# A change to a kernel

A Trainium2 kernel in Tile for eight cores. Each change is traced through the code before it is run; then its result is given, and at the end why.

## The inputs

From the reference program:

~~~python
D_MODEL = 1024
BATCH = 1
SEQ = 1024
DEPTH = 2
CHUNK = 64
N_MIXERS = 2
N_S5 = (DEPTH + 1) // 2
N_GLA = DEPTH // 2
S5_GROUP = 16
S5_GROUPS = D_MODEL // S5_GROUP
S5_STATE = 64
DT_MIN = 1e-3
DT_MAX = 1e-1
GLA_HEADS = 4
GLA_QK = D_MODEL // 2
GLA_DK = GLA_QK // GLA_HEADS
GLA_DV = D_MODEL // GLA_HEADS
GLA_GATE_RANK = 16
GLA_GATE_TAU = 16.0
GLA_IN = 2 * GLA_QK + D_MODEL + GLA_GATE_RANK + D_MODEL
D_FF = 4 * D_MODEL
EPS = 1e-6
kernel_name = "chunk_causal_s5_gla_hybrid"
~~~

The reference program's inputs, by name, type and shape, before any split over the cores:

~~~text
x: bfloat16 [1, 1024, 1024]
c: bfloat16 [1, 1024]
w_ada: bfloat16 [2, 1024, 6144]
b_ada: bfloat16 [2, 6144]
norm_mix: bfloat16 [2, 1024]
norm_mlp: bfloat16 [2, 1024]
s5_a_re: bfloat16 [1, 64, 64]
s5_a_im: bfloat16 [1, 64, 64]
s5_log_dt: bfloat16 [1, 64]
s5_b_re: bfloat16 [1, 64, 64, 16]
s5_b_im: bfloat16 [1, 64, 64, 16]
s5_c_re: bfloat16 [1, 64, 16, 64]
s5_c_im: bfloat16 [1, 64, 16, 64]
s5_d: bfloat16 [1, 1024]
s5_w_glu: bfloat16 [1, 1024, 2048]
gla_w_in: bfloat16 [1, 1024, 3088]
gla_w_gate2: bfloat16 [1, 16, 512]
gla_b_gate: bfloat16 [1, 512]
gla_g_norm: bfloat16 [1, 1024]
gla_w_out: bfloat16 [1, 1024, 1024]
w_ff1: bfloat16 [2, 1024, 4096]
w_ff2: bfloat16 [2, 4096, 1024]
norm_final: bfloat16 [1024]
~~~

## The kernel

This version passes the check below.

~~~python
import math
from contextlib import ExitStack
import numpy as np
import concourse.bass as bass
import concourse.tile as tile
from concourse import mybir
from concourse.kernels.custom_comms.mesh import tile_mesh_allgather_device, tile_mesh_alltoall_device
_R8 = ("core_a", "core_b", "hbm")
ALL = [list(range(8))]
BF = mybir.dt.bfloat16
F32 = mybir.dt.float32
ACT = mybir.ActivationFunctionType
OP = mybir.AluOpType
ET = mybir.EngineType
EPS = 1e-6
MAGIC = 12582912.0
TWO_PI = 6.2831845
def input_shard_spec():
    return {
        "s5_a_re": (None, _R8, None),
        "s5_a_im": (None, _R8, None),
        "s5_log_dt": (None, _R8),
        "s5_b_re": (None, _R8, None, None),
        "s5_b_im": (None, _R8, None, None),
        "s5_c_re": (None, _R8, None, None),
        "s5_c_im": (None, _R8, None, None),
        "s5_d": (None, _R8),
    }
def _const_tables():
    ident = np.eye(128, dtype=np.float32)
    rep = np.zeros((128, 128), np.float32)
    for g in range(8):
        for h in range(16):
            for s in range(8):
                rep[g * 16 + h, s * 16 + h] = 1.0
    maskg = np.zeros((128, 8), np.float32)
    for ch in range(128):
        maskg[ch, ch // 16] = 1.0
    mc = np.zeros((128, 16), np.float32)
    ms = np.zeros((128, 8), np.float32)
    for t in range(128):
        mc[t, t // 8] = 1.0
        ms[t, t % 8] = 1.0
    pw = np.array([7, 6, 5, 4, 3, 2, 1, 0, 1, 2, 3, 4, 5, 6, 7, 8], np.float32)
    cidx = np.arange(128, dtype=np.float32)
    cst = np.concatenate(
        [ident, rep, maskg, np.tile(pw, (128, 1)), np.tile(cidx, (128, 1)), mc, ms], axis=1
    ).astype(np.float32)
    seg = np.zeros((128, 128), np.float32)
    for j in range(8):
        for r in range(j + 1, 8):
            for c in range(16):
                seg[j * 16 + c, r * 16 + c] = 1.0
    seg = np.concatenate([seg, seg.T], axis=1).astype(np.float32)
    pm = np.zeros((8, 8), np.float32)
    for p in range(8):
        pm[p, p] = 1.0
    return cst, pm, seg
def kernel(tc: tile.TileContext, ins: dict, outs: list) -> None:
    nc = tc.nc
    cst_np, pm_np, seg_np = _const_tables()
    CW = cst_np.shape[1]
    cst_d = nc.inline_tensor(cst_np, name="cst_table")
    seg_d = nc.inline_tensor(seg_np, name="seg_table")
    pm_d = nc.inline_tensor(pm_np, name="pm_table")
    out = outs[0]
    with (
        tc.sbuf_pool(name="wp", bufs=1) as wp,
        tc.sbuf_pool(name="sb", bufs=1) as sb,
        tc.psum_pool(name="ps", bufs=1) as ps,
        ExitStack() as ctx,
        ExitStack() as sched,
    ):
        pid = nc.partition_id()
        def W():
            return wp.tile([128, 4096], BF, name="wchunk", tag="W", bufs=12)
        def PA(name="pa"):
            return ps.tile([128, 512], F32, name=name, tag="A", bufs=6)
        def PT(name="pt"):
            return ps.tile([128, 1024], BF, name=name, tag="T", bufs=2)
        KEEP = {"cst", "identb", "pv", "neghalf", "half", "segt", "moda", "xtb", "junkA", "zr", "csb", "modo", "modm", "modo1", "modm1", "moda1", "mods", "nfb", "gnb", "wg2", "wglr"}
        sched.enter_context(tc.manual_schedule(engines={ET.PE, ET.SP, ET.DVE, ET.Activation, ET.Pool}))
        phase = [ctx.enter_context(tc.sbuf_pool(name="s5p", bufs=1))]
        def T(shape, dt, name, tag=None, bufs=1):
            keep = name in KEEP or (name[:2] in ("A_", "rv", "ss", "rs") and name not in ("rsx", "ssx", "rsx1", "sst"))
            return (sb if keep else phase[0]).tile(shape, dt, name=name, tag=tag or name, bufs=bufs)
        x = ins["x"]
        xv = x.rearrange("b (c s) d -> c (b s) d", s=8)
        cst = T([128, CW], F32, "cst")
        prow1 = T([9, 128], BF, "prow1")
        prow2 = T([56, 128], BF, "prow2")
        arow = T([8, 2, 2, 64], BF, "arow")
        dtb = T([128, 8], BF, "dtb")
        BB = T([128, 3, 8, 16], BF, "BB")
        Craw = T([128, 2, 64], BF, "Craw")
        xo = T([128, 8, 128], BF, "xo")
        xtb = T([128, 1024], BF, "xtb")
        pmb = T([128, 8], F32, "pmb")
        bre = ins["s5_b_re"][0].rearrange("g p h -> p g h")
        bim = ins["s5_b_im"][0].rearrange("g p h -> p g h")
        def dup(a):
            return a.unsqueeze(1).broadcast_to([8, 2, 64])
        nc.scalar.dma_start(arow[:, 0], dup(ins["s5_a_re"][0]))
        nc.sync.dma_start(prow1[0:8, :], ins["c"].rearrange("a (k p) -> (a k) p", p=128))
        nc.scalar.dma_start(arow[:, 1], dup(ins["s5_a_im"][0]))
        nc.sync.dma_start(prow1[8:9, :], ins["s5_d"][0:1, :])
        nc.scalar.dma_start(dtb[:], ins["s5_log_dt"][0:1, :].broadcast_to([128, 8]))
        nc.sync.dma_start(cst[:], cst_d[:, :])
        nc.scalar.dma_start(Craw[:, 0, :], ins["s5_c_re"][0].rearrange("g h p -> (g h) p"))
        nc.sync.dma_start(BB[0:64, 0], bre)
        nc.scalar.dma_start(Craw[:, 1, :], ins["s5_c_im"][0].rearrange("g h p -> (g h) p"))
        nc.sync.dma_start(BB[64:128, 0], bim)
        nc.sync.dma_start(BB[0:64, 1], bim)
        nc.sync.dma_start(BB[64:128, 1], bre)
        nc.sync.dma_start(xtb[:], x[0, bass.ds(pid * 128, 128), :])
        ident32 = cst[:, 0:128]
        rep32 = cst[:, 128:256]
        maskg = cst[:, 256:264]
        pw = cst[:, 264:280]
        cidx = cst[:, 280:408]
        maskc = cst[:, 408:424]
        masks = cst[:, 424:432]
        big_dmas = []
        def sync_dep(d, on, why):
            tc.add_manual_dep(
                d.ins, on.ins.name,
                mybir.DependencyInfo(mybir.DependencyClass.Sync, mybir.DependencyReason.DATA),
                reason=why,
            )
        def big_dma(dst, src, hold=None):
            half = dst.shape[1] // 2
            for sl in (slice(0, half), slice(half, 2 * half)):
                d = nc.sync.dma_start(dst[:, sl], src[:, sl])
                if hold is not None:
                    sync_dep(d, hold, "a message goes first")
                    hold = None
                if len(big_dmas) >= 3:
                    sync_dep(d, big_dmas[-3], "bounded loads in flight")
                big_dmas.append(d)
        wada = []
        for l in range(2):
            for kh in range(2):
                t = W()
                wada.append(t)
                big_dma(
                    t[:, 0:3072].rearrange("p (ko c) -> p ko c", ko=4),
                    ins["w_ada"][l, kh * 512 : kh * 512 + 512, bass.ds(pid * 768, 768)].rearrange(
                        "(ko p) c -> p ko c", p=128
                    ),
                )
            if l == 0:
                nc.sync.dma_start(xo[:], xv[:, :, bass.ds(pid * 128, 128)])
        def load_cols(w2d, c0, hold=None):
            t = W()
            big_dma(
                t[:].rearrange("p (ko c) -> p ko c", ko=8),
                w2d[:, c0 : c0 + 512].rearrange("(ko p) c -> p ko c", p=128),
                hold,
            )
            return t[:].rearrange("p (ko c) -> p ko c", ko=8)
        def load_rows(w2d, r0):
            t = W()
            big_dma(
                t[:].rearrange("p (ko c) -> p ko c", ko=4),
                w2d[r0 : r0 + 512, :].rearrange("(ko p) c -> p ko c", p=128),
            )
            return t[:].rearrange("p (ko c) -> p ko c", ko=4)
        nfb = T([128, 1024], BF, "nfb")
        gnb = T([128, 1024], BF, "gnb")
        wg2 = T([16, 512], BF, "wg2")
        wglr = T([128, 8, 16], BF, "wglr")
        nc.sync.dma_start(wglr[:], ins["gla_w_in"][0, :, 2048:2064].rearrange("(ko p) c -> p ko c", p=128))
        nc.sync.dma_start(wg2[:], ins["gla_w_gate2"][0])
        segt = T([128, 256], F32, "segt")
        nc.sync.dma_start(segt[:], seg_d[:, :])
        seg, segT = segt[:, 0:128], segt[:, 128:256]
        nc.sync.dma_start(gnb[:], ins["gla_g_norm"][0:1, :].broadcast_to([128, 1024]))
        nc.sync.dma_start(nfb[:], ins["norm_final"][:].unsqueeze(0).broadcast_to([128, 1024]))
        neghalf = T([128, 8], F32, "neghalf")
        nc.vector.memset(neghalf[:], -0.5)
        halfpi = T([128, 1], F32, "halfpi")
        nc.vector.memset(halfpi[:], math.pi / 2)
        half = T([128, 1], F32, "half")
        nc.vector.memset(half[:], 0.5)
        E = T([128, 8, 15, 16], BF, "E")
        zc = T([128, 8, 129], BF, "zc")
        zs = T([128, 8, 129], BF, "zs")
        nc.vector.memset(E[:, :, 8:15, :], 0.0)
        nc.vector.memset(zc[:, :, 0:1], 0.0)
        nc.vector.memset(zs[:, :, 0:1], 0.0)
        nc.gpsimd.dma_start(prow2[0:16, :], ins["norm_mix"].rearrange("a (k p) -> (a k) p", p=128))
        for l in range(2):
            nc.gpsimd.dma_start(
                prow2[44 + 6 * l : 50 + 6 * l, :],
                ins["b_ada"][l, bass.ds(pid * 768, 768)].rearrange("(k p) -> k p", p=128),
            )
        nc.gpsimd.dma_start(pmb[:], pm_d[bass.ds(pid, 1), :].broadcast_to([128, 8]))
        nc.gpsimd.dma_start(prow2[16:32, :], ins["norm_mlp"].rearrange("a (k p) -> (a k) p", p=128))
        nc.gpsimd.dma_start(prow2[32:40, :], ins["gla_g_norm"].rearrange("a (k p) -> (a k) p", p=128))
        nc.gpsimd.dma_start(prow2[40:44, :], ins["gla_b_gate"].rearrange("a (k p) -> (a k) p", p=128))
        identb = T([128, 128], BF, "identb")
        nc.vector.tensor_copy(identb[:], ident32)
        junkA = T([128, 1024], BF, "junkA")
        def rstd_of(dst, parts, width):
            v = T([128, width], F32, "rv", bufs=2)
            if len(parts) == 2:
                nc.gpsimd.tensor_scalar(v[:], parts[0], parts[1], EPS, OP.add, OP.add)
            else:
                nc.gpsimd.tensor_scalar(v[:], parts[0], EPS, None, OP.add)
            nc.gpsimd.tensor_tensor(dst, v[:], neghalf[:, 0:width], OP.pow)
        pta = PT("a_ps")
        for i in range(2):
            nc.tensor.transpose(pta[:, i * 8 : i * 8 + 8], arow[:, i].rearrange("g r n -> g (r n)"), identb[0:8, 0:8])
        nc.tensor.transpose(pta[:, 16:25], prow1[:], identb[0:9, 0:9])
        dt = T([128, 8], F32, "dt")
        nc.scalar.activation(dt[:], dtb[:], ACT.Exp)
        aa = T([128, 2, 8], F32, "aa")
        nc.vector.tensor_copy(aa[:].rearrange("p i g -> p (i g)"), pta[:, 0:16])
        ar, ai = aa[:, 0, :], aa[:, 1, :]
        ard = T([128, 8], F32, "ard")
        nc.vector.tensor_tensor(ard[:], ar, dt[:], OP.mult)
        g16 = [128, 8, 16]
        pexp = T(g16, F32, "pexp")
        nc.vector.tensor_tensor(pexp[:], ard[:].unsqueeze(2).broadcast_to(g16), pw.unsqueeze(1).broadcast_to(g16), OP.mult)
        mag = T(g16, F32, "mag")
        nc.scalar.activation(mag[:], pexp[:], ACT.Exp)
        trn = T([128, 8], F32, "trn")
        nc.vector.scalar_tensor_tensor(trn[:], ai, 1.0 / (2.0 * math.pi), dt[:], OP.mult, OP.mult)
        def reduce_turns(dst, src, rnd):
            nc.vector.tensor_scalar(rnd, src, MAGIC, MAGIC, OP.add, OP.subtract)
            nc.vector.tensor_tensor(dst, src, rnd, OP.subtract)
        rnd8 = T([128, 8], F32, "rnd8")
        t0 = T([128, 8], F32, "t0")
        reduce_turns(t0[:], trn[:], rnd8[:])
        ptn = T(g16, F32, "ptn")
        rnd16 = T(g16, F32, "rnd16")
        nc.vector.tensor_tensor(ptn[:], t0[:].unsqueeze(2).broadcast_to(g16), pw.unsqueeze(1).broadcast_to(g16), OP.mult)
        ptr = T(g16, F32, "ptr")
        reduce_turns(ptr[:], ptn[:], rnd16[:])
        pv1 = T([128, 9], F32, "pv1")
        nc.vector.tensor_copy(pv1[:], pta[:, 16:25])
        cth = T([128, 8], F32, "cth")
        nc.scalar.activation(cth[:], pv1[:, 0:8], ACT.Tanh, scale=0.5)
        pab = T(g16, F32, "pab")
        nc.scalar.activation(pab[:], ptr[:], ACT.Abs)
        psin = T(g16, F32, "psin")
        nc.scalar.activation(psin[:], ptr[:], ACT.Sin, scale=TWO_PI)
        pcos = T(g16, F32, "pcos")
        nc.scalar.activation(pcos[:], pab[:], ACT.Sin, scale=-TWO_PI, bias=halfpi[:])
        iv = T([128, 4, 8], F32, "iv")
        nc.gpsimd.tensor_tensor(iv[:, 0], ar, ar, OP.mult)
        nc.gpsimd.tensor_tensor(iv[:, 1], ai, ai, OP.mult)
        nc.gpsimd.tensor_tensor(iv[:, 0], iv[:, 0], iv[:, 1], OP.add)
        Cab = T([128, 2, 128], BF, "Cab")
        nc.gpsimd.tensor_copy(Cab[:, 0, 0:64], Craw[:, 0, :])
        nc.gpsimd.tensor_scalar(Cab[:, 0, 64:128], Craw[:, 1, :], -1.0, None, OP.mult)
        nc.gpsimd.tensor_scalar(Cab[:, 1, 0:64], Craw[:, 1, :], -1.0, None, OP.mult)
        nc.gpsimd.tensor_scalar(Cab[:, 1, 64:128], Craw[:, 0, :], -1.0, None, OP.mult)
        nc.gpsimd.tensor_scalar(BB[0:64, 1], BB[0:64, 1], -1.0, None, OP.mult)
        nc.gpsimd.tensor_scalar(BB[:, 2], BB[:, 0], -1.0, None, OP.mult)
        gc = [128, 8, 128]
        ctn = T(gc, F32, "ctn")
        nc.vector.tensor_tensor(
            ctn[:], ptr[:, :, 15:16].broadcast_to(gc), cidx.unsqueeze(1).broadcast_to(gc), OP.mult
        )
        nc.vector.reciprocal(iv[:, 0], iv[:, 0])
        nc.vector.tensor_tensor(iv[:, 1], ar, iv[:, 0], OP.mult)
        nc.vector.tensor_tensor(iv[:, 2], ai, iv[:, 0], OP.mult)
        nc.vector.tensor_scalar(iv[:, 3], iv[:, 2], -1.0, None, OP.mult)
        c2 = T([128, 8], F32, "c2")
        nc.vector.tensor_scalar(c2[:], cth[:], 1.0, 0.5, OP.add, OP.mult)
        cs32 = T([128, 8], F32, "cs32")
        csb = T([128, 8, 2], BF, "csb")
        nc.vector.tensor_tensor(cs32[:], c2[:], pv1[:, 0:8], OP.mult)
        nc.vector.tensor_copy(csb[:, :, 0], cs32[:])
        nc.vector.tensor_tensor(csb[:, :, 1], cs32[:], csb[:, :, 0], OP.subtract)
        crn = T(gc, F32, "crn")
        ctr = T(gc, F32, "ctr")
        nc.vector.tensor_scalar(crn[:], ctn[:], MAGIC, MAGIC, OP.add, OP.subtract)
        ptc = PT("c_ps")
        for i in range(2):
            nc.tensor.transpose(ptc[:, i * 128 : i * 128 + 128], Cab[:, i, :], identb[:])
        ptt = PT("prowT_ps")
        nc.tensor.transpose(ptt[:, 8:64], prow2[:], identb[0:56, 0:56])
        CC = T([128, 3, 8, 16], BF, "CC")
        nc.scalar.copy(CC[:, 0:2].rearrange("p i g h -> p (i g h)"), ptc[:, 0:256])
        nc.scalar.mul(CC[:, 2].rearrange("p g h -> p (g h)"), ptc[:, 0:128], -1.0)
        Cn = CC[:, 0]
        ssx = T([128, 1], F32, "ssx")
        nc.scalar.activation(junkA[:], xtb[:], ACT.Square, scale=1.0 / 32.0, accum_out=ssx[:])
        Lr = T(g16, F32, "Lr")
        nc.vector.tensor_tensor(Lr[:], mag[:], pcos[:], OP.mult)
        Li = T(g16, F32, "Li")
        nc.vector.tensor_tensor(Li[:], mag[:], psin[:], OP.mult)
        fm = T([128, 3, 8], F32, "fm")
        nc.vector.tensor_scalar(
            fm[:, 0:3:2, :], Lr[:, :, 8].unsqueeze(1).broadcast_to([128, 2, 8]), -1.0, None, OP.add
        )
        nc.vector.tensor_copy(fm[:, 1, :], Li[:, :, 8])
        f1 = T([128, 2, 8], F32, "f1")
        f2 = T([128, 2, 8], F32, "f2")
        ff = T([128, 2, 8], F32, "ff")
        nc.vector.tensor_tensor(f1[:], fm[:, 0:2], iv[:, 1:2, :].broadcast_to([128, 2, 8]), OP.mult)
        nc.vector.tensor_tensor(f2[:], fm[:, 1:3], iv[:, 2:4, :], OP.mult)
        nc.vector.tensor_tensor(ff[:], f1[:], f2[:], OP.add)
        b2 = [128, 2, 8, 16]
        Bb = T(b2, F32, "Bb")
        bt = T(b2, F32, "bt")
        nc.vector.tensor_tensor(Bb[:], BB[:, 0:2], ff[:, 0].unsqueeze(1).unsqueeze(3).broadcast_to(b2), OP.mult)
        nc.vector.tensor_tensor(bt[:], BB[:, 1:3], ff[:, 1].unsqueeze(1).unsqueeze(3).broadcast_to(b2), OP.mult)
        nc.vector.tensor_tensor(Bb[:], Bb[:], bt[:], OP.add)
        V = T([128, 8, 8, 16], BF, "V")
        Wm = T([128, 8, 8, 16], BF, "Wm")
        hb = [128, 4, 8, 16]
        def outer(eng, L, p0, M_, hf, name):
            gs = slice(hf * 4, hf * 4 + 4)
            o = T(hb, BF, name, bufs=2)
            eng.tensor_tensor(
                o[:], L[:, gs, p0 : p0 + 8].unsqueeze(3).broadcast_to(hb), M_[:, gs, :].unsqueeze(2).broadcast_to(hb), OP.mult
            )
            return o
        rsx1 = T([128, 1], F32, "rsx1")
        rstd_of(rsx1[:], [ssx[:]], 1)
        rmask = T([128, 16], F32, "rmask")
        nc.vector.tensor_scalar(rmask[:], maskc, rsx1[:], None, OP.mult)
        prm = PA("rm_ps")
        nc.tensor.matmul(prm[0:16, 0:8], rmask[:], masks, start=True, stop=True)
        rrow = T([16, 8], F32, "rrow")
        rsx = T([128, 8], F32, "rsx")
        e2 = [outer(nc.gpsimd, Li, 0, Bb[:, 1], hf, "e2") for hf in range(2)]
        e1 = [outer(nc.vector, Lr, 0, Bb[:, 0], hf, "e1") for hf in range(2)]
        nc.vector.tensor_copy(rrow[:], prm[0:16, 0:8])
        tile_mesh_allgather_device(tc, rsx[:], rrow[:], "R p f -> S (R p) f", replica_groups=ALL)
        nc.vector.tensor_tensor(E[:, 0:4, 0:8, :], e1[0][:], e2[0][:], OP.add)
        nc.vector.tensor_tensor(ctr[:], ctn[:], crn[:], OP.subtract)
        nc.vector.tensor_tensor(E[:, 4:8, 0:8, :], e1[1][:], e2[1][:], OP.add)
        pv = T([128, 64], F32, "pv")
        nc.vector.tensor_copy(pv[:, 8:64], ptt[:, 8:64])
        nsel = T([128, 8], F32, "nsel")
        nown = T([128, 1], F32, "nown")
        nc.vector.tensor_tensor(nsel[:], pv[:, 8:16], pmb[:], OP.mult)
        nc.vector.tensor_reduce(nown[:], nsel[:], mybir.AxisListType.X, OP.add)
        ownv = T([128, 3], F32, "ownv")
        nc.vector.tensor_copy(ownv[:, 2:3], pv1[:, 8:9])
        def mod_gemv(l):
            pmod = PA("mod_ps")
            for b in range(6):
                for ko in range(8):
                    wt = wada[l * 2 + ko // 4][:, 0:3072].rearrange("p (ko c) -> p ko c", ko=4)
                    nc.tensor.matmul(
                        pmod[:, 2 * b : 2 * b + 2],
                        wt[:, ko % 4, b * 128 : b * 128 + 128],
                        csb[:, ko, :],
                        start=(ko == 0),
                        stop=(ko == 7),
                    )
            return pmod
        pte = PT("e_ps")
        ptev = pte[:].rearrange("p (g c) -> p g c", g=8)
        ETt = T([128, 8, 192], BF, "ETt")
        pmod = mod_gemv(0)
        modo = T([128, 6], F32, "modo")
        nc.vector.tensor_tensor(modo[:], pmod[:, 0:12:2], pv[:, 52:58], OP.add)
        nc.vector.tensor_tensor(modo[:], pmod[:, 1:12:2], modo[:], OP.add)
        pmt = PA("modT_ps")
        nc.tensor.transpose(pmt[0:6, 0:128], modo[:], ident32)
        modm = T([6, 128], F32, "modm")
        nc.vector.tensor_copy(modm[:], pmt[0:6, 0:128])
        nc.scalar.activation(crn[:], ctr[:], ACT.Abs)
        w1_, w2_ = [None, None], [None, None]
        w1_[0] = outer(nc.gpsimd, Lr, 8, CC[:, 1], 0, "w1")
        moda = T([48, 128], F32, "moda")
        tile_mesh_allgather_device(tc, moda[:], modm[:], "R p f -> S (R p) f", replica_groups=ALL)
        for hf in range(2):
            gs = slice(hf * 4, hf * 4 + 4)
            for g in range(hf * 4, hf * 4 + 4):
                nc.tensor.transpose(ptev[:, g], E[:, g, 0:8, :].rearrange("p j h -> p (j h)"), identb[:])
            ett = nc.scalar.copy(ETt[:, gs, 0:128], ptev[:, gs])
            nc.vector.tensor_scalar(ETt[:, gs, 128:192], ptev[:, gs, 0:64], -1.0, None, OP.mult)
        xn = T([128, 8, 8, 16], BF, "xn")
        for s in range(8):
            xos = xo[:, s, :].rearrange("p (g h) -> p g h", g=8)
            if s % 4 == 3:
                nc.scalar.mul(xn[:, :, s, :], xos, rsx[:, s : s + 1])
            else:
                nc.vector.tensor_scalar(xn[:, :, s, :], xos, rsx[:, s : s + 1], None, OP.mult)
        sinT = T(gc, BF, "sinT")
        nc.scalar.activation(sinT[:], ctr[:], ACT.Sin, scale=TWO_PI)
        cosT = T(gc, BF, "cosT")
        nc.scalar.activation(cosT[:], crn[:], ACT.Sin, scale=-TWO_PI, bias=halfpi[:])
        M = T([128, 8, 128], BF, "M")
        for hf in range(2):
            pm = PA("m_ps")
            for gg in range(4):
                g = hf * 4 + gg
                for t in range(8):
                    o = gg * 128 + t * 16
                    nc.tensor.matmul(
                        pm[:, o : o + 16],
                        E[:, g, 7 - t : 15 - t, :].rearrange("p j h -> p (j h)"),
                        Cn[:, g, :],
                        start=True,
                        stop=True,
                    )
            nc.scalar.copy(M[:, hf * 4 : hf * 4 + 4, :].rearrange("p g c -> p (g c)"), pm[:])
        ptu = PT("u_ps")
        ptu2 = PT("u_ps2")
        u = T([128, 8, 128], BF, "u")
        def usrc(g):
            return (ptu if g % 2 == 0 else ptu2)[:, g * 128 : g * 128 + 128]
        for g in range(8):
            nc.tensor.transpose(usrc(g), xn[:, g].rearrange("p s h -> p (s h)"), identb[:])
        v1 = [outer(nc.vector, Lr, 8, CC[:, 0], hf, "v1") for hf in range(2)]
        v2 = [outer(nc.vector, Li, 8, CC[:, 1], hf, "v2") for hf in range(2)]
        w2_[0] = outer(nc.gpsimd, Li, 8, CC[:, 2], 0, "w2")
        nc.gpsimd.tensor_tensor(Wm[:, 0:4], w1_[0][:], w2_[0][:], OP.add)
        w1_[1] = outer(nc.gpsimd, Lr, 8, CC[:, 1], 1, "w1")
        w2_[1] = outer(nc.gpsimd, Li, 8, CC[:, 2], 1, "w2")
        nc.gpsimd.tensor_tensor(Wm[:, 4:8], w1_[1][:], w2_[1][:], OP.add)
        for hf in range(2):
            nc.vector.tensor_tensor(V[:, hf * 4 : hf * 4 + 4], v1[hf][:], v2[hf][:], OP.add)
        pmo = PA("mods_ps")
        nc.tensor.transpose(pmo[:, 0:48], moda[:], ident32[0:48, 0:48])
        mods = T([128, 2, 8, 6], F32, "mods")
        mv = mods[:].rearrange("p l r b -> p l (r b)")
        def vec(l, v):
            return mv[:, l, v * 8 : v * 8 + 8]
        Asc = {}
        def make_scales(l):
            for nm, v, base in (("mix", 1, 8), ("mlp", 4, 24)):
                a = T([128, 8], F32, "A_%s%d" % (nm, l))
                nc.vector.scalar_tensor_tensor(
                    a[:], vec(l, v), 1.0, pv[:, base + 8 * l : base + 8 * l + 8], OP.add, OP.mult
                )
                Asc[nm, l] = a
        own = T([128, 2, 8], F32, "own")
        osel = T([128, 2], F32, "osel")
        nc.vector.tensor_tensor(
            own[:], pmo[:, 0:16].rearrange("p (v k) -> p v k", v=2), pmb[:].unsqueeze(1).broadcast_to([128, 2, 8]), OP.mult
        )
        nc.vector.tensor_reduce(osel[:], own[:], mybir.AxisListType.X, OP.add)
        nc.vector.scalar_tensor_tensor(ownv[:, 0:1], osel[:, 1:2], 1.0, nown[:], OP.add, OP.mult)
        nc.vector.tensor_copy(ownv[:, 1:2], osel[:, 0:1])
        dia = T([128, 3, 8], F32, "dia")
        d3 = [128, 3, 8]
        nc.vector.tensor_tensor(
            dia[:], maskg.unsqueeze(1).broadcast_to(d3), ownv[:].unsqueeze(2).broadcast_to(d3), OP.mult
        )
        prep = PA("rep_ps")
        nc.tensor.matmul(prep[:, 0:24], rep32, dia[:].rearrange("p v g -> p (v g)"), start=True, stop=True)
        gsd = T([128, 3, 8], F32, "gsd")
        nc.vector.tensor_copy(gsd[:].rearrange("p v g -> p (v g)"), prep[:, 0:24])
        Dd = T([128, 8, 128], BF, "Dd")
        nc.gpsimd.tensor_tensor(
            Dd[:], ident32.unsqueeze(1).broadcast_to(gc), gsd[:, 2, :].unsqueeze(2).broadcast_to(gc), OP.mult
        )
        for g in range(8):
            if g % 2 == 0:
                nc.vector.tensor_scalar(u[:, g, :], usrc(g), gsd[:, 0, g : g + 1], gsd[:, 1, g : g + 1], OP.mult, OP.add)
            else:
                nc.scalar.activation(
                    u[:, g, :], usrc(g), ACT.Identity, scale=gsd[:, 0, g : g + 1], bias=gsd[:, 1, g : g + 1]
                )
        nc.vector.tensor_copy(mods[:, 0], pmo[:, 0:48].rearrange("p (r b) -> p r b", r=8))
        z = T([128, 8, 128], BF, "z")
        zin = T([128, 8, 128], BF, "zin")
        zi2 = T([128, 8, 128], BF, "zi2")
        zt = T([128, 8, 8, 16], BF, "zt")
        pws = []
        for hf in range(2):
            pw1, pw2 = PA("w_ps"), PA("w2_ps")
            pws.append((pw1, pw2))
            for gg in range(4):
                g = hf * 4 + gg
                nc.tensor.matmul(pw1[:, gg * 128 : gg * 128 + 128], ETt[:, g, 0:128], u[:, g, :], start=True, stop=True)
                nc.tensor.matmul(pw2[:, gg * 128 : gg * 128 + 128], ETt[:, g, 64:192], u[:, g, :], start=True, stop=True)
        pmod1 = mod_gemv(1)
        def rotate_in(hf):
            gs = slice(hf * 4, hf * 4 + 4)
            p1, p2 = (p[:].rearrange("p (g c) -> p g c", g=4) for p in pws[hf])
            nc.vector.tensor_tensor(zin[:, gs, :], p1, cosT[:, gs, :], OP.mult)
            nc.vector.tensor_tensor(zi2[:, gs, :], p2, sinT[:, gs, :], OP.mult)
            nc.vector.tensor_tensor(zin[:, gs, :], zin[:, gs, :], zi2[:, gs, :], OP.add)
        def scan_out(hf, eng):
            gs = slice(hf * 4, hf * 4 + 4)
            for g in range(hf * 4, hf * 4 + 4):
                nc.vector.tensor_tensor_scan(
                    z[:, g, :], mag[:, g, 15:16].broadcast_to([128, 128]), zin[:, g, :], 0.0, OP.mult, OP.add
                )
            eng.tensor_tensor(zc[:, gs, 1:129], z[:, gs, :], cosT[:, gs, :], OP.mult)
            eng.tensor_tensor(zs[:, gs, 1:129], z[:, gs, :], sinT[:, gs, :], OP.mult)
        def y_out(hf):
            py = PA("y_ps")
            for gg in range(4):
                g = hf * 4 + gg
                o = py[:, gg * 128 : gg * 128 + 128]
                nc.tensor.matmul(o, u[:, g, :], Dd[:, g, :], start=True, stop=False)
                nc.tensor.matmul(o, u[:, g, :], M[:, g, :], start=False, stop=False)
                nc.tensor.matmul(o, zc[:, g, 0:128], V[:, g].rearrange("p t h -> p (t h)"), start=False, stop=False)
                nc.tensor.matmul(o, zs[:, g, 0:128], Wm[:, g].rearrange("p t h -> p (t h)"), start=False, stop=True)
            return nc.scalar.activation(
                zt[:, :, hf * 4 : hf * 4 + 4, :].rearrange("p t g h -> p g t h"),
                py[:].rearrange("p (g t h) -> p g t h", g=4, t=8),
                ACT.Gelu_apprx_tanh,
            )
        rotate_in(0)
        scan_out(0, nc.gpsimd)
        y_out(0)
        rotate_in(1)
        scan_out(1, nc.vector)
        gelu_out = y_out(1)
        make_scales(0)
        zr = T([128, 1024], BF, "zr")
        tile_mesh_alltoall_device(
            tc, zr[:], zt[:].rearrange("p t g h -> p (t g h)"), "R (S c) f -> S (R c) f", replica_groups=ALL
        )
        modo1 = T([128, 6], F32, "modo1")
        nc.vector.tensor_tensor(modo1[:], pmod1[:, 0:12:2], pv[:, 58:64], OP.add)
        nc.vector.tensor_tensor(modo1[:], pmod1[:, 1:12:2], modo1[:], OP.add)
        pmt1 = PA("modT_ps")
        nc.tensor.transpose(pmt1[0:6, 0:128], modo1[:], ident32)
        modm1 = T([6, 128], F32, "modm1")
        nc.vector.tensor_copy(modm1[:], pmt1[0:6, 0:128])
        moda1 = T([48, 128], F32, "moda1")
        tile_mesh_allgather_device(tc, moda1[:], modm1[:], "R p f -> S (R p) f", replica_groups=ALL)
        ctx.close()
        phase[0] = ctx.enter_context(tc.sbuf_pool(name="late", bufs=1, reuse_waits="tile"))
        nc.gpsimd.tensor_scalar(gnb[:], gnb[:], 0.5, None, OP.mult)
        h4 = [128, 4, 128]
        smask = T(h4, F32, "smask")
        nc.gpsimd.memset(smask[:], 1.0)
        nc.gpsimd.memset(smask[:, :, 0:1], 0.0)
        gbuf = T([128, 8192], BF, "gbuf", tag="oa")
        gcur = [0]
        def carve(shape, name):
            n = int(np.prod(shape[1:]))
            v = gbuf[:, gcur[0] : gcur[0] + n]
            gcur[0] += n
            if len(shape) == 3:
                v = v.rearrange("p (a b) -> p a b", a=shape[1])
            elif len(shape) == 4:
                v = v.rearrange("p (a b c) -> p a b c", a=shape[1], b=shape[2])
            return v
        scT = carve([128, 4, 128], "scT")
        nc.gpsimd.memset(scT[64:128, :, 0:64], 0.0)
        segb = T([128, 128], BF, "segb")
        nc.gpsimd.tensor_copy(segb[:], seg)
        gates = {}
        def make_gate(l, v, scale):
            g32 = T([128, 8], F32, "g32", bufs=2)
            gb = T([128, 2, 8], BF, "gb", bufs=2)
            nc.vector.tensor_scalar(g32[:], vec(l, v), scale, None, OP.mult)
            nc.vector.tensor_copy(gb[:, 0], g32[:])
            nc.vector.tensor_tensor(gb[:, 1], g32[:], gb[:, 0], OP.subtract)
            gt = T([128, 1024], F32, "gate%d%d" % (l, v))
            for n in range(2):
                pg = PA("gate_ps")
                for k in range(4):
                    kb = n * 4 + k
                    for i in range(2):
                        nc.tensor.matmul(
                            pg[:, k * 128 : k * 128 + 128], gb[:, i, kb : kb + 1].broadcast_to([128, 128]), identb[:],
                            start=(i == 0), stop=(i == 1),
                        )
                nc.scalar.copy(gt[:, n * 512 : n * 512 + 512], pg[:])
            gates[l, v] = gt
        zT = T([128, 8, 16, 8], BF, "zT")
        for hf in range(2):
            ptz = PT("z_ps")
            for t in range(4):
                o = (hf * 4 + t) * 128
                nc.tensor.transpose(ptz[:, t * 128 : t * 128 + 128], zr[:, o : o + 128], identb[:])
            zsrc = ptz[:, 0:512].rearrange("p (t r c) -> p r c t", t=4, r=8)
            zdst = zT[:, :, :, hf * 4 : hf * 4 + 4]
            if hf == 0:
                nc.vector.tensor_copy(zdst, zsrc)
            else:
                nc.scalar.copy(zdst, zsrc)
        PIECES = ((0, 512), (512, 256), (768, 256))
        xr = T([128, 1024], F32, "xr")
        wglu = ins["s5_w_glu"][0]
        zk = [zT[:, k].rearrange("p c t -> p (c t)") for k in range(8)]
        ssq = T([128, 4], F32, "ssq", bufs=2)
        def square_piece(i, ss):
            o, w = PIECES[i]
            nc.scalar.activation(
                junkA[:, o : o + w], xr[:, o : o + w], ACT.Square, scale=1.0 / 32.0, accum_out=ss[:, i : i + 1]
            )
        def glu_out(i, sg, pvl):
            o, w = PIECES[i]
            nc.vector.tensor_tensor(sg, sg, pvl, OP.mult)
            nc.vector.tensor_tensor(xr[:, o : o + w], sg, xtb[:, o : o + w], OP.add)
        sgs = []
        for n in range(2):
            ns = slice(n * 512, n * 512 + 512)
            wg = load_cols(wglu, 1024 + n * 512, ett if n == 0 else None)
            wv = load_cols(wglu, n * 512)
            pgt = PA("glu_g")
            for k in range(8):
                nc.tensor.matmul(pgt[:], zk[k], wg[:, k, :], start=(k == 0), stop=(k == 7))
            th = T([128, 512], F32, "glu_th", tag="f0", bufs=2)
            nc.scalar.activation(th[:], pgt[:], ACT.Tanh, scale=0.5)
            sg = T([128, 512], F32, "glu_sg", tag="f1", bufs=2)
            if n == 0:
                make_gate(0, 2, 0.5)
                nc.vector.scalar_tensor_tensor(sg[:], th[:], 1.0, gates[0, 2][:, ns], OP.add, OP.mult)
                pvl = PA("glu_v")
                for k in range(8):
                    nc.tensor.matmul(pvl[:], zk[k], wv[:, k, :], start=(k == 0), stop=(k == 7))
                glu_out(0, sg[:], pvl[:])
            else:
                nc.vector.scalar_tensor_tensor(sg[:], th[:], 1.0, gates[0, 2][:, ns], OP.add, OP.mult)
                square_piece(0, ssq)
                for i in (1, 2):
                    o = PIECES[i][0] - 512
                    pvl = PA("glu_v")
                    for k in range(8):
                        nc.tensor.matmul(pvl[:, 0:256], zk[k], wv[:, k, o : o + 256], start=(k == 0), stop=(k == 7))
                    glu_out(i, sg[:, o : o + 256], pvl[:, 0:256])
                    square_piece(i, ssq)
        def layer1_vectors():
            pmo1 = PA("mods_ps")
            nc.tensor.transpose(pmo1[:, 0:48], moda1[:], ident32[0:48, 0:48])
            nc.vector.tensor_copy(mods[:, 1], pmo1[:, 0:48].rearrange("p (r b) -> p r b", r=8))
            make_scales(1)
        def rstd_of_row(ss, tag):
            s01 = T([128, 1], F32, "s01", bufs=2)
            v = T([128, 1], F32, "rv1", bufs=2)
            rs = T([128, 1], F32, "rs_row", bufs=2)
            nc.vector.tensor_scalar(s01[:], ss[:, 0:1], ss[:, 1:2], EPS, OP.add, OP.add)
            nc.vector.tensor_tensor(v[:], ss[:, 2:3], s01[:], OP.add)
            nc.gpsimd.tensor_tensor(rs[:], v[:], neghalf[:, 0:1], OP.pow)
            return rs
        KO = (0, 5, 1, 6, 2, 7, 3, 4)
        def norm_T(l, nm, vsh, ss, filler=None):
            rs = rstd_of_row(ss, "%s%d" % (nm, l))
            if filler is not None:
                filler()
            hn = T([128, 640], BF, "hn")
            hn2 = T([128, 384], BF, "hn2")
            nc.vector.tensor_scalar(hn[:], xr[:, 0:640], rs[:], None, OP.mult)
            nc.scalar.mul(hn2[:], xr[:, 640:1024], rs[:])
            pts = [PT("h_ps"), PT("h_ps2")]
            for k in range(8):
                hk = hn[:, k * 128 : k * 128 + 128] if k < 5 else hn2[:, k * 128 - 640 : k * 128 - 512]
                nc.tensor.transpose(pts[k // 5][:, k * 128 : k * 128 + 128], hk, identb[:])
            hT = T([128, 8, 128], BF, "hT", bufs=2)
            A = Asc[nm, l]
            sh = vec(l, vsh)
            for k in range(8):
                src = pts[k // 5][:, k * 128 : k * 128 + 128]
                if k < 5:
                    nc.vector.tensor_scalar(hT[:, k, :], src, A[:, k : k + 1], sh[:, k : k + 1], OP.mult, OP.add)
                else:
                    nc.scalar.activation(hT[:, k, :], src, ACT.Identity, scale=A[:, k : k + 1], bias=sh[:, k : k + 1])
            return hT
        def residual_piece(py, i, gate, ss):
            o, w = PIECES[i]
            tt = T([128, 512], F32, "res_t", tag="f2", bufs=2)
            nc.vector.tensor_tensor(tt[:, 0:w], py, gate[:, o : o + w], OP.mult)
            nc.vector.tensor_tensor(xr[:, o : o + w], xr[:, o : o + w], tt[:, 0:w], OP.add)
            square_piece(i, ss)
        def mlp(l, ss, filler=None, holds={}, inside=None):
            hT = norm_T(l, "mlp", 3, ss, filler)
            w1 = ins["w_ff1"][l]
            w2 = ins["w_ff2"][l]
            aT = T([128, 32, 128], BF, "aT")
            for m in range(8):
                w1c = load_cols(w1, m * 512, holds.get(m))
                pa = PA("ff1")
                for mi in range(4):
                    for i, ko in enumerate(KO):
                        nc.tensor.matmul(
                            pa[:, mi * 128 : mi * 128 + 128], w1c[:, ko, mi * 128 : mi * 128 + 128], hT[:, ko, :],
                            start=(i == 0), stop=(i == 7),
                        )
                if m == 2 and inside is not None:
                    inside()
                rl = T([128, 512], F32, "relu", bufs=2)
                nc.scalar.activation(rl[:], pa[:], ACT.Relu)
                nc.vector.tensor_tensor(
                    aT[:, m * 4 : m * 4 + 4, :].rearrange("p a b -> p (a b)"), rl[:], rl[:], OP.mult
                )
            py = [PA("ff2")[:, 0:w] for _, w in PIECES]
            w2c = [load_rows(w2, kc * 512) for kc in range(8)]
            def mm(kk, i):
                o, w = PIECES[i]
                nc.tensor.matmul(
                    py[i], aT[:, kk, :], w2c[kk // 4][:, kk % 4, o : o + w], start=(kk == 0), stop=(kk == 31)
                )
            for kk in range(24):
                for i in range(3):
                    mm(kk, i)
            ss2 = T([128, 4], F32, "ssq", bufs=2)
            for i in range(3):
                for kk in range(24, 32):
                    mm(kk, i)
                residual_piece(py[i], i, gates[l, 5], ss2)
            return ss2
        def inside_mlp0():
            make_gate(0, 5, 1.0)
            layer1_vectors()
            make_gate(1, 2, 1.0)
            make_gate(1, 5, 1.0)
        ssq = mlp(0, ssq, None, {2: gelu_out}, inside_mlp0)
        win = ins["gla_w_in"][0]
        hT = norm_T(1, "mix", 0, ssq)
        pgl = ps.tile([128, 512], F32, name="glr_ps", tag="T", bufs=2)
        for i, ko in enumerate(KO):
            nc.tensor.matmul(pgl[0:16, 0:128], wglr[:, ko, :], hT[:, ko, :], start=(i == 0), stop=(i == 7))
        glrT = T([16, 128], BF, "glrT")
        nc.vector.tensor_copy(glrT[:], pgl[0:16, 0:128])
        def heads_T(p, w, heads):
            for h in heads:
                for ko in range(8):
                    nc.tensor.matmul(
                        p[:, h * 128 : h * 128 + 128], w[:, ko, h * 128 : h * 128 + 128], hT[:, ko, :],
                        start=(ko == 0), stop=(ko == 7),
                    )
        def tok_proj(p, c0, hold=None):
            w = load_cols(win, c0, hold)
            for ko in range(8):
                nc.tensor.matmul(p[:], hT[:, ko, :], w[:, ko, :], start=(ko == 0), stop=(ko == 7))
        wk = load_cols(win, 512)
        pk = PA("k_ps")
        pga = ps.tile([128, 512], F32, name="gate_pre", tag="T", bufs=2)
        for h in range(4):
            nc.tensor.matmul(pga[:, h * 128 : h * 128 + 128], wg2[:, h * 128 : h * 128 + 128], glrT[:], start=True, stop=True)
        zg = T(h4, F32, "zg", tag="f0", bufs=2)
        nc.vector.tensor_tensor(
            zg[:], pga[:].rearrange("p (h t) -> p h t", h=4), pv[:, 48:52].unsqueeze(2).broadcast_to(h4), OP.add
        )
        za = T(h4, F32, "za", tag="f1", bufs=2)
        zb = T(h4, F32, "zb", tag="f2", bufs=2)
        nc.scalar.activation(za[:], zg[:], ACT.Tanh, scale=0.5)
        nc.vector.scalar_tensor_tensor(zb[:], za[:], -1.0, za[:], OP.mult, OP.max)
        lnv = T(h4, F32, "lnv", tag="f1", bufs=2)
        nc.scalar.activation(lnv[:], zb[:], ACT.Ln, scale=0.5, bias=half[:])
        la = T(h4, F32, "la", tag="f2", bufs=2)
        nc.vector.scalar_tensor_tensor(la[:], zg[:], 0.0, lnv[:], OP.min, OP.add)
        gcs = T(h4, F32, "gcs", tag="f0", bufs=2)
        nc.vector.tensor_tensor_scan(
            gcs[:].rearrange("p h t -> p (h t)"), smask[:].rearrange("p h t -> p (h t)"),
            la[:].rearrange("p h t -> p (h t)"), 0.0, OP.mult, OP.add,
        )
        kx = T(h4, F32, "kx", tag="f1", bufs=2)
        nc.vector.tensor_tensor(kx[:], gcs[:, :, 127:128].broadcast_to(h4), gcs[:], OP.subtract)
        gtm = T([128, 4], F32, "gtm")
        nc.vector.tensor_copy(gtm[:], gcs[:, :, 127])
        kd = T(h4, BF, "kd")
        nc.scalar.activation(kd[:], kx[:], ACT.Exp, scale=1.0 / 16.0)
        kx0 = T([128, 4, 64], F32, "kx0")
        nc.vector.tensor_tensor(kx0[:], gcs[:, :, 63:64].broadcast_to([128, 4, 64]), gcs[:, :, 0:64], OP.subtract)
        gtr = T([128, 4], F32, "gtr")
        tile_mesh_alltoall_device(tc, gtr[:], gtm[:], "R (S c) f -> S (R c) f", replica_groups=ALL, stream="decay")
        heads_T(pk, wk, range(4))
        vb = carve([128, 1024], "vb")
        pvv = [PA("v_ps") for _ in range(2)]
        for n in range(2):
            tok_proj(pvv[n], 1024 + n * 512)
        nc.scalar.copy(vb[:, 0:512], pvv[0][:])
        pk4 = pk[:].rearrange("p (h t) -> p h t", h=4)
        kT2 = carve(h4, "kT2")
        nc.vector.tensor_tensor(kT2[:], pk4, kd[:], OP.mult)
        nc.scalar.copy(vb[:, 512:1024], pvv[1][:])
        kd0 = T([128, 4, 64], BF, "kd0")
        nc.scalar.activation(kd0[:], kx0[:], ACT.Exp, scale=1.0 / 16.0)
        ptk = PT("kt_ps")
        for h in range(4):
            nc.tensor.transpose(ptk[:, h * 128 : h * 128 + 128], kT2[:, h], identb[:])
        xg = T(h4, F32, "xg", tag="f2", bufs=2)
        nc.vector.tensor_tensor(
            xg[:], seg.unsqueeze(1).broadcast_to(h4), gtr[:].unsqueeze(2).broadcast_to(h4), OP.mult
        )
        ktok = carve([128, 4, 128], "ktok")
        nc.vector.tensor_copy(ktok[:].rearrange("p h d -> p (h d)"), ptk[:, 0:512])
        qT = carve(h4, "qT")
        kvm = carve([128, 1024], "kvm")
        pkv = [PA("kv_ps") for _ in range(2)]
        for h in range(4):
            nc.tensor.matmul(
                pkv[h // 2][:, (h % 2) * 256 : (h % 2) * 256 + 256], ktok[:, h, :], vb[:, h * 256 : h * 256 + 256],
                start=True, stop=True,
            )
        pdg = PA("dg_ps")
        nc.tensor.matmul(pdg[:], segT, xg[:].rearrange("p h t -> p (h t)"), start=True, stop=True)
        pq = PA("q_ps")
        heads_T(pq, load_cols(win, 0), range(4))
        nc.scalar.copy(kvm[:, 0:512], pkv[0][:])
        kv_out = nc.vector.tensor_copy(kvm[:, 512:1024], pkv[1][:])
        kT0 = T([128, 4, 64], BF, "kT0")
        nc.vector.tensor_tensor(kT0[:], pk4[:, :, 0:64], kd0[:], OP.mult)
        kvr = T([128, 1024], BF, "kvr")
        tile_mesh_alltoall_device(tc, kvr[:], kvm[:], "R (S c) f -> S (R c) f", replica_groups=ALL)
        wx = T(h4, BF, "wx")
        nc.scalar.activation(wx[:].rearrange("p h t -> p (h t)"), pdg[:], ACT.Exp, scale=1.0 / 16.0)
        nc.vector.tensor_tensor(wx[:], wx[:], segb[:].unsqueeze(1).broadcast_to(h4), OP.mult)
        nc.scalar.mul(qT[:].rearrange("p h t -> p (h t)"), pq[:], 128.0 ** -0.5)
        dd = T([128, 4, 2], F32, "dd")
        nc.scalar.activation(dd[:], gcs[:, :, 63:128:64], ACT.Exp, scale=1.0 / 16.0)
        srg = carve([128, 1024], "srg")
        ths = []
        def r_out(n, prr):
            th = T([128, 512], F32, "glu_th", tag="f0", bufs=2)
            nc.scalar.activation(th[:], prr[:], ACT.Tanh, scale=0.5)
            nc.vector.scalar_tensor_tensor(th[:], th[:], 1.0, prr[:], OP.add, OP.mult)
            nc.vector.tensor_tensor(srg[:, n * 512 : n * 512 + 512], th[:], gnb[:, n * 512 : n * 512 + 512], OP.mult)
        psc = PA("sc_ps")
        for h in range(4):
            o = h * 128
            nc.tensor.matmul(psc[0:64, o : o + 64], kT0[:, h, :], qT[:, h, 0:64], start=True, stop=True)
            nc.tensor.matmul(psc[:, o + 64 : o + 128], kT2[:, h, :], qT[:, h, 64:128], start=True, stop=True)
        pscv = psc[:].rearrange("p (h t) -> p h t", h=4)
        nc.vector.tensor_copy(scT[0:64, :, :], pscv[0:64])
        nc.vector.tensor_copy(scT[64:128, :, 64:128], pscv[64:128, :, 64:128])
        ppx = [PA("px_ps") for _ in range(2)]
        for h in range(4):
            nc.tensor.matmul(
                ppx[h // 2][:, (h % 2) * 256 : (h % 2) * 256 + 256], wx[:, h, :], kvr[:, h * 256 : h * 256 + 256],
                start=True, stop=True,
            )
        pst = carve([128, 1024], "pst")
        nc.scalar.copy(pst[:, 0:512], ppx[0][:])
        st_out = nc.vector.tensor_copy(pst[:, 512:1024], ppx[1][:])
        sst = T([128, 1024], BF, "sst")
        tile_mesh_alltoall_device(tc, sst[:], pst[:], "R (S c) f -> S (R c) f", replica_groups=ALL)
        prr = [PA("r_ps"), PA("r_ps")]
        tok_proj(prr[0], 2064)
        tok_proj(prr[1], 2064 + 512)
        qd = carve([128, 4, 2, 64], "qd")
        nc.vector.tensor_tensor(
            qd[:], qT[:].rearrange("p h (c t) -> p h c t", c=2), dd[:].unsqueeze(3).broadcast_to([128, 4, 2, 64]), OP.mult
        )
        r_out(0, prr[0])
        r_out(1, prr[1])
        og = carve([128, 1024], "og")
        pos = [PA("o_ps") for _ in range(4)]
        for h in range(4):
            nc.tensor.matmul(pos[h][:, 0:256], scT[:, h, :], vb[:, h * 256 : h * 256 + 256], start=True, stop=False)
        for h in (0, 2, 1, 3):
            nc.tensor.matmul(
                pos[h][:, 0:256], qd[:, h].rearrange("p c t -> p (c t)"), sst[:, h * 256 : h * 256 + 256],
                start=False, stop=True,
            )
        ss4 = T([128, 4], F32, "ss4")
        rs4 = T([128, 4], F32, "rs4")
        os_ = T([128, 4, 256], F32, "os_")
        for h in (0, 1, 2, 3):
            nc.scalar.activation(
                junkA[:, 0:256], pos[h][:, 0:256], ACT.Square, scale=1.0 / 16.0, accum_out=ss4[:, h : h + 1]
            )
        for h in (2, 3, 0, 1):
            nc.vector.tensor_tensor(os_[:, h], pos[h][:, 0:256], srg[:, h * 256 : h * 256 + 256], OP.mult)
        for hp in range(2):
            rstd_of(rs4[:, 2 * hp : 2 * hp + 2], [ss4[:, 2 * hp : 2 * hp + 2]], 2)
        ogT = T([128, 8, 128], BF, "hT", tag="hT", bufs=2)
        wout = ins["gla_w_out"][0]
        wos = [load_cols(wout, 0), load_cols(wout, 512)]
        pyo = [PA("wout_ps")[:, 0:w] for _, w in PIECES]
        for hp in range(2):
            for h in (2 * hp, 2 * hp + 1):
                nc.vector.tensor_scalar(og[:, h * 256 : h * 256 + 256], os_[:, h], rs4[:, h : h + 1], None, OP.mult)
            pto = PT("og_ps")
            for k in range(4 * hp, 4 * hp + 4):
                nc.tensor.transpose(pto[:, (k % 4) * 128 : (k % 4) * 128 + 128], og[:, k * 128 : k * 128 + 128], identb[:])
            dst = ogT[:, 4 * hp : 4 * hp + 4, :].rearrange("p k t -> p (k t)")
            nc.scalar.copy(dst, pto[:, 0:512])
        ssq = T([128, 4], F32, "ssq", bufs=2)
        for i, (o, w) in enumerate(PIECES):
            oo = o % 512
            for k in range(8):
                nc.tensor.matmul(pyo[i], ogT[:, k, :], wos[o // 512][:, k, oo : oo + w], start=(k == 0), stop=(k == 7))
            residual_piece(pyo[i], i, gates[1, 2], ssq)
        ssq = mlp(1, ssq, None, {2: kv_out, 3: st_out})
        rs = rstd_of_row(ssq, "fin")
        on = T([128, 1024], BF, "on")
        nc.vector.scalar_tensor_tensor(on[:], xr[:], rs[:], nfb[:], OP.mult, OP.mult)
        oa = T([128, 8, 1024], BF, "oa", tag="oa")
        tile_mesh_allgather_device(tc, oa[:], on[:], "R p f -> S p R f", replica_groups=ALL)
        nc.sync.dma_start(out[0].rearrange("(r p) d -> p r d", p=128), oa[:])
~~~

## The check

Each version is built for the chip and then run in the instruction-level simulator with its race detector on. The run must end, and the outputs must be finite and agree with the reference within bounds. A version can fail by a data race, a semaphore race, a deadlock, NaN or inf, wrong values, a read of memory that it has not written, or a refusal by the build. The simulator fills memory that was never written with NaN and refuses most reads of bytes that still belong to an earlier tile. Tile gives a tile its slot at its first write; tiles of one tag take their slots in the order in which the code first writes them, while other ready work may be reordered; a deadlock over slots is found when the kernel is built.

## Change 1, to the kernel above

~~~diff
--- before.py
+++ after.py
@@ -4,6 +4,8 @@
 import concourse.bass as bass
 import concourse.tile as tile
 from concourse import mybir
+from concourse.libnrt import PhysicalAddress
+from concourse.replica_groups import get_dma_mask_from_physical, logical_to_physical_core_id
 from concourse.kernels.custom_comms.mesh import tile_mesh_allgather_device, tile_mesh_alltoall_device
 _R8 = ("core_a", "core_b", "hbm")
 ALL = [list(range(8))]
@@ -26,6 +28,11 @@
         "s5_c_im": (None, _R8, None, None),
         "s5_d": (None, _R8),
     }
+def _route(arm, a, b):
+    base = arm.logical - arm.logical % 8
+    pa = logical_to_physical_core_id(base + a, arm.node_id_4)
+    pb = logical_to_physical_core_id(base + b, arm.node_id_4)
+    return PhysicalAddress.from_phys(pb, node_id=arm.node_id_4), get_dma_mask_from_physical(pa, pb)
 def _const_tables():
     ident = np.eye(128, dtype=np.float32)
     rep = np.zeros((128, 128), np.float32)
@@ -876,5 +883,15 @@
         on = T([128, 1024], BF, "on")
         nc.vector.scalar_tensor_tensor(on[:], xr[:], rs[:], nfb[:], OP.mult, OP.mult)
         oa = T([128, 8, 1024], BF, "oa", tag="oa")
-        tile_mesh_allgather_device(tc, oa[:], on[:], "R p f -> S p R f", replica_groups=ALL)
+        with tc.collective(replica_groups=ALL, shared_outs=[oa[:]], sems=1) as cc:
+            (recv,) = cc.sems
+            for arm in tc.SwitchCoreId([ET.Pool], n=128):
+                me = arm.logical % 8
+                to, mask = _route(arm, me, 0)
+                cc.remote_dma(
+                    oa[:, me, :], on[:], remote_sem=recv, pid=to.pnc, routing_id=to.rid, dma_engine_mask=mask
+                )
+                if me == 0:
+                    total = sum(_route(arm, r, 0)[1].bit_count() for r in range(8))
+                    cc.wait_inc(recv, total, acquire=[oa[:]])
         nc.sync.dma_start(out[0].rearrange("(r p) d -> p r d", p=128), oa[:])
~~~

### Trace

**Step 1. The diff in order.**
- Hunk 1 imports `PhysicalAddress`, `get_dma_mask_from_physical` and `logical_to_physical_core_id`. It touches no memory.
- Hunk 2 adds `_route(arm, a, b)`, a build-time helper that returns core b's address and a DMA-engine mask for the pair a to b.
- Hunk 3 removes the last `tile_mesh_allgather_device` (`"R p f -> S p R f"`, `on` into `oa`). It adds a hand-written collective with one semaphore `recv`, a Pool `SwitchCoreId`, one `remote_dma` per core and one `wait_inc` under `if me == 0`. The buffers are `on` [128, 1024] BF and `oa` [128, 8, 1024] BF, tag "oa". The closing SP store of `oa[:]` to `out[0]` is unchanged.

**Step 2. Does `_route` send each core to the right place?**
Every call in the change has b = 0.
- For arm.logical = 0, base = 0 and the pair is (0, 0).
- For logical = 3, base = 0 and the pair is (3, 0).
- For logical = 7, the pair is (7, 0).
- For logical = 11 among the n=128 arms, base = 8, me = 3 and the target is logical core 8, the first of that group of eight.

The address returned is `PhysicalAddress.from_phys(pb, ...)`, the receiver's, and the mask is taken from (pa, pb). The target is consistent: always the first core of the group. The bodies of the imported helpers are not printed.

**Step 3. Shapes, bounds and engine legality of the new operand.**
`oa[:, me, :]` with me = 0, 3, 7 is a [128, 1024] slice at element offsets 0, 3072 and 7168. The last one ends at 8192, which is the tile's end. The source `on[:]` is [128, 1024] BF, so dtype and shape match and no cast is asked for. Partitions come from dim 0 on both sides. Both operands lie in SBUF, which a DMA may reach. The send is issued from Pool, the engine that the switch names. Nothing is out of bounds.

**Step 4. Does the source exist before the send?**
`nc.vector.scalar_tensor_tensor(on[:], xr[:], rs[:], nfb[:], ...)` writes all 1024 columns of `on` on VectorE. The Pool DMA reads the same tile, so Tile sees a read after a write and supplies the semaphore. This dependency is on the tracked tile access, so the source is in order.

**Step 5. Can the count at core 0 disagree with the arrivals?**
`total = sum(_route(arm, r, 0)[1].bit_count() for r in range(8))` adds one unit for each engine in each sender's mask, for r = 0 through 7. Each sender uses the mask from the same function with the same arguments: `_route(arm, me, 0)` on core r equals `_route(arm, r, 0)` on core 0. If each engine of a mask posts one increment, the sum is exactly all eight messages, core 0's message to itself included. The Trainium skill's DMA page says participating engines each post a +1 after their data, and that only the full count means everything has landed. The wait asks for the full sum, so no partial value passes. How `cc.remote_dma` posts increments under a mask is not printed, so the equality is plausible rather than proved. The count shows no fault.

**Step 6. Could a sender overwrite core 0's old tile?**
`oa` shares tag "oa" with `gbuf`, bufs=1, so it takes `gbuf`'s slot. A fast core 5 could write core 0's slot while core 0 still reads `og` or `srg` there. The collective is opened with `shared_outs=[oa[:]]`, which names the remotely written buffer, and collectives have ready signals that peers wait for. The expansion is not printed. On core 0 the GLA stage ends before `wout`, and a whole MLP follows it, but this local order does not by itself hold back a peer's send. This cannot be called a failure from the shown lines.

**Step 7. Who writes `oa` on core 0?**
The eight senders write slots 0 to 7:
- core 0 writes columns 0 to 1023 of the flat row;
- core 4 writes 4096 to 5119;
- core 7 writes 7168 to 8191.

All 8192 elements are covered. `cc.wait_inc(recv, total, acquire=[oa[:]])` then orders the SP store behind them. Core 0 delivers a correct `out`.

**Step 8. Who writes `oa` on core 3?**
The arm for me = 3 runs `remote_dma(oa[:, 3, :], on[:], ..., pid=to.pnc, ...)` with `to` equal to core 0. The destination is `oa` in core 0's SBUF, not its own. No other core targets core 3, because every call passes b = 0. The branch `if me == 0` is false, so there is no wait and no acquire either.

The removed allgather wrote R = 0..7 into `oa` on every core S. In the new code nothing replaces that for S = 1..7. Cores 1, 2, 4, 5, 6 and 7 run the same way: zero of 8192 elements are written locally.

**Step 9. Does anything on core 3 read `oa`?**
`nc.sync.dma_start(out[0].rearrange("(r p) d -> p r d", p=128), oa[:])` stands outside the switch, with no condition on the core. All eight cores execute it. On cores 1 to 7 it reads 16 KiB per partition that were never written under the name `oa`.

**Step 10. What do those bytes hold?**
`gbuf` is [128, 8192] BF, 16384 bytes, and `oa` is 8 × 1024 × 2 = 16384 bytes, the same slot. The carves are scT 512, vb 1024, kT2 512, ktok 512, qT 512, kvm 1024, srg 1024, pst 1024, qd 512 and og 1024, 7680 elements in all. So the first 7680 elements still hold `gbuf`'s finite GLA values and belong to that earlier tile. The last 512 were never written through `gbuf`. Both cases are what the check refuses: bytes of an earlier tile, or bytes with no write.

Declaring `oa` in `shared_outs` may satisfy the builder that the tile has a writer, so the build need not complain. It moves no bytes on cores 1 to 7.

**Step 11. Could it still show another way?**
If the simulator let the read through, `out` on cores 1 to 7 would hold `vb`, `srg` and the like: wrong values, or NaN in the tail. Only a check that reads core 0's output alone and tolerates the stale read would let it through; the page does not say which cores are compared. No wait on cores 1 to 7 hangs, since they wait on nothing of `recv`.

**Step 12. Weighing.**
Route, shapes, source order and core 0's count raise no shown fault. The certain one is the unconditional store of `oa` on seven cores where only core 0 receives data. It occurs on every schedule and is met at the read, before any output comparison. The forecast is a refused read of another tile's or unwritten bytes, with wrong values as the second possibility.

Verdict before the run: it reads memory that it has not written, or goes out of bounds (chance of passing: 12 in 100).

### Result

The version read memory that it had not written, or went out of bounds.

~~~text
concourse.bass_interp.WorkerFailure: Worker process crashed during simulation: 2 (exit code 1), 3 (exit code 1), 5 (exit code 1), 6 (exit code 1), 7 (exit code 1)
Worker 2 raised RuntimeError: Attempt to read data for sbuf tensor oa_2216 (id: 262) accessed memory that's potentially conflicting with
- ctn_230 (line 93, id: 51)
- gbuf_690 (line 93, id: 116)
(The 
~~~

## Why change 1 failed

Another version passed the same check. Against the failing version:

~~~diff
--- before.py
+++ after.py
@@ -885,7 +885,7 @@
         oa = T([128, 8, 1024], BF, "oa", tag="oa")
         with tc.collective(replica_groups=ALL, shared_outs=[oa[:]], sems=1) as cc:
             (recv,) = cc.sems
-            for arm in tc.SwitchCoreId([ET.Pool], n=128):
+            for arm in tc.SwitchCoreId([ET.Pool, ET.SP], n=128):
                 me = arm.logical % 8
                 to, mask = _route(arm, me, 0)
                 cc.remote_dma(
@@ -894,4 +894,4 @@
                 if me == 0:
                     total = sum(_route(arm, r, 0)[1].bit_count() for r in range(8))
                     cc.wait_inc(recv, total, acquire=[oa[:]])
-        nc.sync.dma_start(out[0].rearrange("(r p) d -> p r d", p=128), oa[:])
+                    nc.sync.dma_start(out[0].rearrange("(r p) d -> p r d", p=128), oa[:])
~~~

In the change only core 0 receives. Each arm takes `to, mask = _route(arm, me, 0)`, so all eight `remote_dma` calls write core 0's `oa`, and `cc.wait_inc(recv, total, acquire=[oa[:]])` stands under `if me == 0`. The closing `nc.sync.dma_start(..., oa[:])` stands after the switch, so every core runs it.

On cores 1 to 7 nothing writes `oa`. The store, placed after the join, waits there for the largest count over the arms, and the join pads their count up to it. The wait is met without a byte arriving. SP then reads 16384 bytes per partition that still belong to earlier tiles: `gbuf`, which shares tag "oa", and `ctn`, whose overlap is likely in the part that no carve covers. The message names both tiles. Workers 2, 3, 5, 6 and 7 are listed; 4 and 8 run the same code but are not named. The store was in the passing kernel too; the allgather, filling `oa` on every core, protected it.

The repair moves the store under `if me == 0` and adds `ET.SP` to the switch, so SP branches too. That cures the bad read.

A chip (not run) has no such check and would store stale bytes to `out` from cores 1 to 7. Whether that harms depends on whether `out` is private to each core, which the printed code does not show.

The trace in hindsight. The forecast was right. Step 9 decided it: the store stands "outside the switch, with no condition on the core", while step 8 leaves seven cores without a writer.

Step 11 is false in "they wait on nothing of `recv`": the store follows the join, so on those cores it waits for the largest count, met by padding. Step 8's "there is no wait" holds for the arm only. Step 11's "NaN in the tail" was a guess; the message also names `ctn_230` under `oa`.

The carve sum of 7680 and both 16384-byte sizes recount correctly. Steps 5 and 6 rested on unprinted lines; the passing version keeps the same routes, count and `shared_outs`, so the check accepts them, which proves nothing for a chip. It also shows that a store on core 0 alone satisfies the check.

To carry over. When an all-core gather is replaced by sends to one core, check that every later read of the gathered buffer is confined to that core. A wait met through a join's padding does not show that data arrived.
